# A change to a kernel

A Trainium2 kernel in raw Bass. Each change is traced through the code before it is run; then its result is given, and at the end why.

## The inputs

From the reference program:

~~~python
D_MODEL = 1024
BATCH = 1
SEQ = 512
DEPTH = 2
DEC_BATCH = 8
DEC_SEQ = 4
PAST_LEN = 2048
PAGE_SIZE = 128
N_EVEN = (DEPTH + 1) // 2
N_ODD = DEPTH // 2
D_SCONV = D_MODEL // 2
SCONV_W = 3
RET_HEADS = 4
RET_DK = (D_MODEL // 2) // RET_HEADS
RET_DV = RET_DK
RET_CHUNK = 128
ROPE_BASE = 10000.0
NSA_HEADS = 16
NSA_KV = 4
NSA_GROUP = NSA_HEADS // NSA_KV
NSA_DH = D_MODEL // NSA_HEADS
CMP_LEN = 32
CMP_STRIDE = 16
CMP_HIDDEN = 2 * NSA_DH
SLC_BLOCK = 64
SLC_TOPN = 16
WINDOW = 512
Q_BLOCK = 128
D_FF = 256 * ((8 * D_MODEL // 3 + 255) // 256)
FFN_W = 3
ALPHA = (2.0 * DEPTH) ** 0.25
BETA = (8.0 * DEPTH) ** -0.25
LN_EPS = 1e-5
NEG_INF = -1e30
FORCE_BONUS = 1e4
EVEN_SPLITS = [D_SCONV, D_SCONV, D_SCONV, RET_HEADS * RET_DK, RET_HEADS * RET_DK, RET_HEADS * RET_DV, RET_HEADS * RET_DV]
D_IN_EVEN = sum(EVEN_SPLITS)
D_MIX_EVEN = D_SCONV + RET_HEADS * RET_DV
ODD_SPLITS = [NSA_HEADS * NSA_DH] + [NSA_KV * NSA_DH] * 6 + [3 * NSA_HEADS]
~~~

The reference program's inputs, by name, type and shape:

~~~text
x_prompt: float32 [1, 512, 1024]
x_sample: float32 [8, 4, 1024]
state_sconv: float32 [1, 8, 2, 512]
state_ret: float32 [1, 8, 4, 128, 128]
cache_cmp_k: float32 [1, 160, 128, 4, 64]
cache_cmp_v: float32 [1, 160, 128, 4, 64]
cache_slc_k: float32 [1, 160, 128, 4, 64]
cache_slc_v: float32 [1, 160, 128, 4, 64]
cache_win_k: float32 [1, 8, 512, 4, 64]
cache_win_v: float32 [1, 8, 512, 4, 64]
state_ffn_conv: float32 [2, 8, 2, 2816]
page_table: int32 [8, 16]
w_in_even: float32 [1, 1024, 3584]
sconv_w: float32 [1, 3, 512]
sconv_b: float32 [1, 512]
ret_gn_g: float32 [1, 512]
w_out_even: float32 [1, 1024, 1024]
w_in_odd: float32 [1, 1024, 2608]
cmp_pe: float32 [1, 2, 32, 64]
cmp_w1: float32 [1, 2, 2048, 128]
cmp_w2: float32 [1, 2, 128, 64]
w_out_odd: float32 [1, 1024, 1024]
ln_mix_g: float32 [2, 1024]
ln_mix_b: float32 [2, 1024]
ffn_w_up: float32 [2, 1024, 5632]
ffn_conv_w: float32 [2, 3, 2816]
ffn_conv_b: float32 [2, 2816]
ffn_w_down: float32 [2, 2816, 1024]
ln_ffn_g: float32 [2, 1024]
ln_ffn_b: float32 [2, 1024]
~~~

## The kernel

This version passes the check below. Parts that the changes do not touch are left out, as marked.

~~~python
from contextlib import ExitStack
import numpy as np
import concourse.bass as bass
from concourse import mybir
F32 = mybir.dt.float32
F32R = mybir.dt.float32r
I32 = mybir.dt.int32
ALU = mybir.AluOpType
ACT = mybir.ActivationFunctionType
AX = mybir.AxisListType
MAP = 53080
D = 1024
SEQ, NB, NT = 512, 8, 4
# ... lines 14 to 23 left out
NC = PAST // 16
NCMP = NC - 1
# ... lines 26 to 28 left out
W = 512
# ... lines 30 to 43 left out
class Steps:
    def __init__(self, sem, names):
        self.sem, self.n = sem, len(names)
        self.index = {name: k for k, name in enumerate(names)}
    def at(self, name, r=0):
        return r * self.n + (self.index[name] + 1)
# ... lines 50 to 94 left out
    c["earlier"] = np.tile((j[None, :] < j[:, None]).astype(float).reshape(1, -1), (128, 1))
# ... lines 96 to 107 left out
def build(nc, A):
    ctx = ExitStack()
    with ctx:
        def sem(name):
            return ctx.enter_context(nc.semaphore(name))
        ptab = ctx.enter_context(nc.sbuf_tensor("ptab", [1, NB * NPG], I32))
        ps = ctx.enter_context(nc.psum_tensor("ps", [128, 8, 512], F32))
# ... lines 115 to 125 left out
        R = [place("x_parts", 0, BIG_AT, F32R), place("big_parts", BIG_AT, RING_AT, F32R),
             place("piece_parts", RING_AT, RING_AT + 4 * 1024, F32R), place("hidden_parts", SLOTS_AT, SLOTS_AT + FC * T, F32R),
             place("gates_w_low", GATES_AT, GATES_AT + WG, F32R), place("gates_w_high", GATES_AT + WG, REST_AT, F32R)]
# ... lines 129 to 160 left out
        chunk_hi = [v.rearrange("p (pg n) -> p pg n", n=32) for v in chunk_hi]
# ... lines 162 to 165 left out
        at = 0
# ... lines 167 to 173 left out
        at = 0
# ... lines 175 to 184 left out
        at = 0
# ... lines 186 to 265 left out
        RD = Steps(sem("rope_dve"), ["sin", "cos", "add"])
        RP = Steps(sem("ret_pe"), ["kT", "vT", "sc", "o", "kv"])
        RV = Steps(sem("ret_dve"), ["kn", "st", "qd", "state"])
        RA = Steps(sem("ret_act"), ["vn", "o"])
        SP_ = Steps(sem("rets_pe"), ["kT", "vT", "sc", "o"])
        SV = Steps(sem("rets_dve"), ["kn", "st", "qd", "vb"])
        SA = Steps(sem("rets_act"), ["vn", "o"])
# ... lines 273 to 276 left out
        ya = Steps(sem("conv_pool"), ["hist", "up", "us", "t0", "t1", "s1", "t2", "s2", "keep"])
# ... lines 278 to 292 left out
        fa = Steps(sem("ffn_act"), ["gelu"])
        fd = Steps(sem("ffn_dve"), ["c0", "c1", "c2"])
        fp = Steps(sem("ffn_pool"), ["in", "out"])
# ... lines 296 to 300 left out
        KVR = 8
# ... lines 302 to 328 left out
        growv = grow.rearrange("p (b w) -> p b w", b=3)
# ... lines 330 to 334 left out
        vcc = alloc(512, e).rearrange("p (b n) -> p b n", b=2)
        qb = alloc(256, e).rearrange("p (b g n) -> p b g n", b=2, g=2)
        pc = alloc(128, e)
        pj = alloc(136, e)
        score, rank_a, rank_b = alloc(NSLC), alloc(NSLC), alloc(NSLC)
        pt_all = alloc(23 * 128, e).rearrange("p (t n) -> p t n", t=23)
        cmpx = sc_s[:, 0:NSLC * NSLC].rearrange("p (m n) -> p m n", m=NSLC)
        assert e[0] <= raw_at + 3 * 1024, e[0] - raw_at
        pt_s = [pt_all[:, t, :] for t in range(16)]
        pt_w = [pt_all[:, 16 + t, :] for t in range(4)]
        pt_c, pt_fs, pt_fw = (pt_all[:, 20 + t, :] for t in range(3))
        def pt4(q):
            return pt_all[:, 4 * q:4 * q + 4, :].rearrange("p t n -> p (t n)")
        win_k = big[:, 8:12, 0:W].rearrange("p (b g) n -> p b g n", b=2)
        bs_s = [big[:, 16, 0:512], big[:, 19, 0:512]]
        hid_s = [big[:, 17, 0:512], big[:, 18, 0:512]]
        s_nm, s_sum, s_fac = soft[:, 20:23], soft[:, 23:26], soft[:, 26:29]
        tab_in = sem("tab_in")
        turn, turn_v, turn_a = sem("turn"), sem("turn_v"), sem("turn_a")
        slot_in = [sem(f"slot_in{s}") for s in range(4)]
        kv_store = sem("kv_store")
        NP = Steps(sem("prep_pe"), ["gate", "gT", "grow", "V0", "V1", "V2", "V3", "F", "k1", "v1", "k2", "v2"])
        NA = Steps(sem("prep_act"), ["sig", "V0", "V2", "C", "Bk", "hk", "Bv", "hv"])
        ND = Steps(sem("prep_dve"), ["C", "X", "gtok", "gm", "grow", "V1", "V3", "F", "ca0", "cb0", "prek", "ca1", "cb1", "prev", "kcc", "vcc"])
        U = range(8)
        QT = (3,3,1,1,0,0,2,2)
        LEAD = {"o": 2, "t": 1, "ta": 1}
        class Units:
            def __init__(self, names):
                self.sem = {k: sem(f"unit_{k}") for k in names.split()}
            def done(self, eng, name, R, u):
                eng.wait_ge(self.sem[name], R * 8 + (u + 1 + LEAD.get(name, 0)))
        UN = Units("s t o e ta dm mx rc fa p")
        CD = Steps(sem("cmp_dve"), ["mask0", "mx0", "sub0", "mask1", "mx1", "sub1", "sum0", "rc0", "fa0", "mul0",
                                    "sum1", "rc1", "fa1", "mul1"])
        cmp_zero, cmp_s, cmp_e, cmp_t, cmp_copy = (sem(n) for n in ("cmp_zero", "cmp_s", "cmp_e", "cmp_t", "cmp_copy"))
        half_of = [slice(0, 64), slice(64, 128)]
# ... lines 372 to 379 stand in the diff
        XQ = sem("qb_ready")
        win_in = sem("win_in")
        win_out = sem("win_out")
        smp_zero = sem("smp_zero")
        half_in = sem("half_in")
        x_whole, w1_hi, w1_lo = sem("x_whole"), sem("w1_hi"), sem("w1_lo")
        chunk_high, chunk_low, chunk_free = sem("chunk_high"), sem("chunk_low"), sem("chunk_free")
        CHUNKS = {"ck0": 0, "ck1": 8, "cv0": 16, "cv1": 24}
        def chunk_rows(v, name):
            sl = CHUNKS[name] // 8
            return v.rearrange("p (s n) -> p s n", s=4)[:, sl, :].rearrange("p (pg c n) -> p c pg n", pg=NPG, c=8)
        def page_numbers(eng, r, b, first=0, count=NPG, ahead=0):
            _, pages = nc.values_load_multi_w_load_instructions(ptab[0:1, bass.ds(r * 32 + (32 * ahead + b * NPG + first), count)],
                                                               engines=(eng.engine,), min_val=0, max_val=NPHYS - 1,
                                                               skip_runtime_bounds_check_because="a page table holds pages")
            return pages
        def load_pages(eng, cache, slot, pages, first=0, landed=None):
            for g, v in enumerate(pages):
                eng.dma_start(slots[:, slot, (first + g) * 256:(first + g + 1) * 256],
                              A[cache][bass.ds(v, 1), :, :].rearrange("a p n -> (a p) n")).then_inc(landed or slot_in[slot], 16)
        def key_pages(sp, r, last):
            def after(name):
                sp.wait_ge(XP.sem, XP.at(name, r))
                sp.sem_inc(turn, 1)
            half = NPG // 2
            for b in range(2):
                pages = page_numbers(sp, r, b)
                after(f"ck{b}")
                load_pages(sp, "slc_k", b, pages)
            if not last:
                pages = page_numbers(sp, r, 0, ahead=1)
                after("ss0")
                load_pages(sp, "cmp_k", 0, pages)
                pages = page_numbers(sp, r, 1, 0, half, ahead=1)
                after("ss1")
                load_pages(sp, "cmp_k", 1, pages)
            pages = page_numbers(sp, r, 1, 0, half)
            after("cv1")
# ... lines 418 to 442 left out
        def NSA_PE(pe, product):
# ... lines 444 to 507 left out
            pe.wait_ge(ND.sem, ND.at("vcc"))
# ... lines 509 to 560 left out
            pe.sem_inc(chunk_free, 4)
            pe.sem_inc(UN.sem["o"], LEAD["o"])
            pe.sem_inc(UN.sem["t"], LEAD["t"])
# ... lines 564 to 577 left out
            def pair(r):
                prev = not (isinstance(r, int) and r == 0)
                def compress(v, b, cs=range(8)):
                    name = ("ck0", "ck1", "cv0", "cv1")[2 * v + b]
                    dst = [ps[:, 2 * b + part, :].rearrange("p (g pg n) -> p pg g n", g=4, pg=NPG) for part in range(2)]
                    for c in cs:
                        n = 32 * r + (CHUNKS[name] + c + 1)
                        high = chunk_hi[c % 4].rearrange("p pg (g n) -> p pg g n", g=4)
                        low = chunk_rows(slots_low, name)[:, c, :, :].rearrange("p pg (g n) -> p pg g n", g=4)
                        wc = [slice((part * 8 + c) * 128, (part * 8 + c + 1) * 128) for part in range(2)]
                        pe.wait_ge(chunk_high, n)
                        for part in range(2):
                            pe.matmul(dst[part], w1_h[:, v, wc[part]], high, start=c == 0, stop=False)
                            pe.matmul(dst[part], w1_l[:, v, wc[part]], high, start=False, stop=False)
                        pe.wait_ge(chunk_low, n)
                        pe.matmul(dst[0], w1_h[:, v, wc[0]], low, start=False, stop=c == 7).then_inc(chunk_free, 1)
                        mm = pe.matmul(dst[1], w1_h[:, v, wc[1]], low, start=False, stop=c == 7)
                    if 7 in cs:
                        mm.then_inc(XP.sem, 1)
                if not prev:
                    pe.wait_ge(smp_zero, 3)
                    pe.wait_ge(w1_lo, 8)
                for b in range(2):
                    compress(0, b)
                for b in range(2):
                    pe.wait_ge(XA.sem, XA.at(f"h{b}", r))
                    hg = hid_s[b].rearrange("p (g h n) -> p g h n", g=2, h=2)
                    for g2 in range(2):
                        mm = pe.matmul(ps[64 * g2:64 * g2 + 64, 4, b * 256:b * 256 + 254].rearrange("p (g n) -> p g n", g=2),
                                       w2[:, 0, :], hg[:, :, g2, 0:NCMP], start=True, stop=True)
                    mm.then_inc(XP.sem, 1)
                    if b == 0:
                        compress(1, 0, range(4))
                compress(1, 0, range(4, 6))
                pe.wait_ge(XQ, 1 + r)
                pe.wait_ge(XD.sem, XD.at("kc1", r))
                for b in range(2):
                    for g in range(2):
                        mm = pe.matmul(ps[64 * b:64 * b + 64, 6, 0:NCMP], qb[:, b, g, :], kcc[:, b, g, 0:NCMP], start=g == 0, stop=g == 1)
                mm.then_inc(XP.sem, 1)
                compress(1, 0, range(6, 8))
                pe.wait_ge(XD.sem, XD.at("cp", r))
                pe.matmul(ps[:, 6, 128:128 + NCMP], K["heads_sum"], pc[:, 0:NCMP], start=True, stop=True).then_inc(XP.sem, 1)
# ... lines 621 to 627 stand in the diff
                    pe.wait_ge(slot_in[b], 256 * (2 + 2 * r))
                pages = [slots[:, b, :].rearrange("p (pg g n) -> p pg g n", pg=NPG, g=2) for b in range(2)]
                for t in (2, 3, 0, 1):
                    if t == 0:
                        values(0)
                        pe.wait_ge(XD.sem, XD.at("pre2", r))
                    for g in range(2):
                        for b in range(2):
                            pe.matmul(ps[64 * b:64 * b + 64, t, :].rearrange("p (pg n) -> p pg n", pg=4), qb[:, b, g, :],
                                      pages[b][:, 4 * t:4 * t + 4, g, :], start=g == 0, stop=g == 1)
                for b in range(2):
                    for g in range(2):
                        mm = pe.matmul(ps[64 * b:64 * b + 64, 4, 0:32], qb[:, b, g, :], big[:, KS + g, SEQ:T],
                                       start=g == 0, stop=g == 1)
                    mm.then_inc(XP.sem, 1)
# ... lines 643 to 649 stand in the diff
                for b in range(2):
                    p0 = slice(64 * b, 64 * b + 64)
                    for g in range(2):
                        mm = pe.matmul(ps[p0, 7, 256:288], qb[:, b, g, :], big[:, KW + g, SEQ:T], start=g == 0, stop=g == 1)
                mm.then_inc(XP.sem, 1)
                pe.wait_ge(XD.sem, XD.at("sv", r))
                compress(1, 1)
                pe.wait_ge(XD.sem, XD.at("pg", r))
                pe.transpose(ps[0:NCMP, 6, 256:384], pc[:, 0:NCMP], K["ident"]).then_inc(XP.sem, 1)
                pe.wait_ge(XD.sem, XD.at("sP", r))
                for q in range(4):
                    if q == 2:
                        pe.wait_ge(XD.sem, XD.at("wP", r))
                        for t in range(4):
                            pe.transpose(ps[:, 5, t * 128:(t + 1) * 128], sc_w[:, t * 128:(t + 1) * 128], K["ident"])
                        pe.transpose(ps[0:32, 4, 128:256], sc_w[:, 512:544], K["ident"]).then_inc(XP.sem, 1)
                        pe.wait_ge(XD.sem, XD.at("pre3", r))
                    for t in range(4):
                        k0 = (4 * q + t) * 128
                        mm = pe.transpose(ps[:, q, t * 128:(t + 1) * 128], sc_s[:, k0:k0 + 128], K["ident"])
                    if q == 3:
                        pe.wait_ge(XA.sem, XA.at("tc", r))
                        mm = pe.transpose(ps[0:32, 6, 384:512], sc_s[:, 2048:2080], K["ident"])
                    mm.then_inc(XP.sem, 1)
                pe.wait_ge(XA.sem, XA.at("tw", r))
                values(1)
                pe.wait_ge(XD.sem, XD.at("ts1", r))
                pe.wait_ge(XA.sem, XA.at("ts3", r))
                pe.wait_ge(XD.sem, XD.at("vc1", r))
                out = [ps[64 * b:64 * b + 64, 7, 0:256] for b in range(2)]
                mine = [slice(64 * b, 64 * b + 64) for b in range(2)]
                for b in range(2):
                    pe.matmul(out[b], pt_c[0:NCMP, mine[b]], vcc[0:NCMP, b, :], start=True, stop=False)
                for t in range(4):
                    for b in range(2):
                        wv = big[:, 12 + 2 * b + t // 2, (t % 2) * 256:(t % 2) * 256 + 256]
                        pe.matmul(out[b], pt_w[t][:, mine[b]], wv, start=False, stop=False)
# ... lines 687 to 692 left out
                for t in range(16):
                    for b in range(2):
                        mm = pe.matmul(out[b], pt_s[t][:, mine[b]], slots[:, 2 + b, t * 256:(t + 1) * 256],
                                       start=False, stop=t == 15)
                        if t == 15:
                            mm.then_inc(XP.sem, 1)
                pe.wait_ge(XD.sem, XD.at("pv", r))
                for g in range(2):
                    mm = pe.transpose(ps[:, 7, 256 + g * 128:384 + g * 128], sc_w[:, g * 128:(g + 1) * 128], K["ident"])
                mm.then_inc(XP.sem, 1)
# ... lines 703 to 705 left out
            pe.wait_ge(XD.sem, XD.at("ov", 3))
            product("out1", lambda k: (bigs[:, ATT_H + k, :], bigs[:, ATT_L + k, :]), lambda k: pe.wait_ge(att_lo, 1 + k // 4), shift=2)
        def NSA_ACT(act, take, hi):
# ... lines 709 to 715 left out
            for g in range(4):
                for par in range(2):
                    src = big[64 * (g % 2):64 * (g % 2) + 64, KVR + 2 + g // 2, 0:SEQ].rearrange("p (n c r) -> p r c n", c=8, r=2)
                    op = act.activation(c_p[64 * par:64 * par + 64, 1, :, g, :], src[:, par, :, :], ACT.Copy)
# ... lines 720 to 727 left out
            def q_copy(row, gp):
                act.activation(q_st[gp].unsqueeze(1), big[:, bass.ds(row, 1), 0:SEQ], ACT.Copy).then_inc(q_in, 1)
# ... lines 730 to 745 left out
            def round_(i, gp, last):
# ... lines 747 to 751 left out
                for u in U:
# ... lines 753 to 755 left out
                    if u == 3:
                        act.wait_ge(x_whole, R + 1)
                        act.activation(w1_h_pieces[:, bass.ds(R, 1), :], w1_pieces[:, bass.ds(R, 1), :], ACT.Copy).then_inc(w1_hi, 1)
                UN.done(act, "o", R, 7)
                act.sem_inc(turn_a, 1)
                act.activation(big[:, bass.ds(i + 4 * gp, 1), 0:SEQ], ps[:, 7, :].unsqueeze(1), ACT.Copy).then_inc(out_free, 1)
            act.wait_ge(ND.sem, ND.at("vcc"))
            q_copy(0, 0)
            act.sem_inc(out_free, 1)
            act.sem_inc(UN.sem["ta"], LEAD["ta"])
# ... lines 766 to 787 left out
            def pair(r):
                def first(c, between=()):
                    b = c % 2
                    act.wait_ge(XP.sem, XP.at(("ck0", "ck1", "cv0", "cv1")[c], r))
                    if c >= 2:
                        act.wait_ge(XD.sem, XD.at(f"pre{c - 2}", r))
# ... lines 794 to 796 left out
                    act.wait_ge(XD.sem, XD.at(f"pre{c}", r))
                    h = hid_s[b].rearrange("p (g n) -> p g n", g=4)[:, :, 0:NCMP]
# ... lines 799 to 803 left out
                high(r, "cv0", 0, 1, 2, 3)
                first(1)
                high(r, "cv0", 4, 5, 6, 7)
                high(r, "cv1", 0, 1)
                act.wait_ge(XD.sem, XD.at("cmx", r))
                act.activation(pc[:, 0:NCMP], ps[:, 6, 0:NCMP], ACT.Exp, bias=s_nm[:, 0:1], accum_out=s_sum[:, 0:1]).then_inc(XA.sem, 1)
                high(r, "cv1", 2, 3)
                first(2)
                high(r, "cv1", 4, 5)
                act.wait_ge(XD.sem, XD.at("smx", r))
                act.activation(sc_s, sc_s, ACT.Exp, bias=s_nm[:, 1:2], accum_out=s_sum[:, 1:2]).then_inc(XA.sem, 1)
                high(r, "cv1", 6)
                act.wait_ge(XD.sem, XD.at("wmx", r))
                act.activation(sc_w, sc_w, ACT.Exp, bias=s_nm[:, 2:3], accum_out=s_sum[:, 2:3]).then_inc(XA.sem, 1)
                high(r, "cv1", 7)
                first(3)
                act.wait_ge(XP.sem, XP.at("tc", r))
                act.activation(pt_c[0:NCMP, :], ps[0:NCMP, 6, 256:384], ACT.Copy).then_inc(XA.sem, 1)
                act.wait_ge(XP.sem, XP.at("tw", r))
                act.activation(pt4(4), ps[:, 5, :], ACT.Copy)
                act.activation(pt_fw[0:32, :], ps[0:32, 4, 128:256], ACT.Copy).then_inc(XA.sem, 1)
                act.wait_ge(XP.sem, XP.at("ts2", r))
                act.activation(pt4(2), ps[:, 2, :], ACT.Copy).then_inc(XA.sem, 1)
                act.wait_ge(XP.sem, XP.at("ts3", r))
# ... lines 828 to 831 left out
            act.wait_ge(XD.sem, XD.at("ov", 3))
# ... lines 833 to 837 left out
        def NSA_DVE(ve, take, lo):
            feed_in1(ve, lo, lambda i, q, scale: take("in1", i, q, scale) if q % 2 else None)
            ve.wait_ge(freed[0], SB["out1"])
            for g in range(4):
                for par in range(2):
                    src = big[64 * (g % 2):64 * (g % 2) + 64, KVR + g // 2, 0:SEQ].rearrange("p (n c r) -> p r c n", c=8, r=2)
                    op = ve.tensor_copy(c_p[64 * par:64 * par + 64, 0, :, g, :], src[:, par, :, :])
# ... lines 845 to 848 left out
            for h in range(2):
                for g2 in range(2):
                    ve.tensor_tensor(gate_c[:, h, 16 * g2:16 * g2 + 16].rearrange("p (q x) -> p q x", q=2),
                                     by_pair[:, 2 * h:2 * h + 2, 0, :, g2],
                                     K["cmp_valid"].rearrange("p (q n) -> p q n", q=4)[:, 2 * h:2 * h + 2, 0:1].to_broadcast([128, 2, 8]),
                                     ALU.mult)
# ... lines 855 to 858 left out
            ve.tensor_tensor(grow_m.rearrange("p b w t -> p b (w t)"), ps[:, 7, 0:96].rearrange("p (b t) -> p b t", b=3),
                             K["token_of_row"].unsqueeze(1).to_broadcast([128, 3, 32]), ALU.mult).then_inc(ND.sem, 1)
            ve.wait_ge(ND.sem, ND.at("gm"))
            ve.tensor_reduce(growv, grow_m, AX.X, ALU.add).then_inc(ND.sem, 1)
# ... lines 863 to 884 left out
            for h in range(2):
                ve.wait_ge(cmp_s, h + 1)
                mask = K["cmp_mask"].rearrange("p (q n) -> p q n", q=4)[:, 2 * h:2 * h + 2, :].unsqueeze(2).to_broadcast([128, 2, 8, 32])
# ... lines 888 to 892 left out
                ve.tensor_tensor(rows_c[:, h, :, :], rows_c[:, h, :, :], nmax_c[:, h, :].unsqueeze(2).to_broadcast([128, 32, 32]),
# ... lines 894 to 896 left out
            for h in range(2):
# ... lines 898 to 900 left out
                cmp(f"fa{h}", ve.tensor_tensor(rsum_c[:, h, :], rsum_c[:, h, :], gate_c[:, h, :], ALU.mult))
                ve.tensor_tensor(rows_c[:, h, :, :], rows_c[:, h, :, :], rsum_c[:, h, :].unsqueeze(2).to_broadcast([128, 32, 32]),
                                 ALU.mult).then_inc(CD.sem, 1)
            def a(R, u):
# ... lines 905 to 908 left out
                ve.tensor_tensor(d, d, K["causal"].unsqueeze(1).to_broadcast([128, 2, 128]), ALU.add).then_inc(UN.sem["dm"], 1)
                UN.done(ve, "dm", R, u)
                ve.tensor_reduce(nmax[:, br, :], ps[:, 2 * br:2 * br + 2, 0:n], AX.X, ALU.max, negate=True).then_inc(UN.sem["mx"], 1)
            def b(i, gp, u):
# ... lines 913 to 918 left out
                ve.tensor_tensor(fac[:, br, :].unsqueeze(1), fac[:, br, :].unsqueeze(1),
                                 gtok[:, qt, bass.ds(i + 4 * gp, 1), 2 * br:2 * br + 2], ALU.mult).then_inc(UN.sem["fa"], 1)
                UN.done(ve, "fa", R, u)
                for k in range(2):
                    pr = prob[:, br, 512 * k:512 * k + n]
                    op = ve.tensor_scalar(pr, pr, fac[:, br, k:k + 1], None, ALU.mult)
                op.then_inc(UN.sem["p"], 1)
            def round_(i, gp, last):
# ... lines 927 to 932 left out
                ve.tensor_tensor(w1_l_pieces[:, bass.ds(R, 1), :], w1_pieces[:, bass.ds(R, 1), :],
                                 as_f32(w1_h_pieces)[:, bass.ds(R, 1), :], ALU.subtract).then_inc(w1_lo, 1)
                if not last:
                    whole_row(R + 1)
            def whole_row(m):
                ve.tensor_tensor(x_rows[:, bass.ds(m, 1), :], as_f32(xhs)[:, bass.ds(m, 1), :], as_f32(xls)[:, bass.ds(m, 1), :],
                                 ALU.add).then_inc(x_whole, 1)
            def low(r, name, *cs):
                low_rows, rows = chunk_rows(slots_low, name), chunk_rows(span(F, SLOTS_AT, 4 * 4096), name)
                for c in cs:
                    ve.wait_ge(chunk_high, 32 * r + (CHUNKS[name] + c + 1))
                    ve.tensor_tensor(low_rows[:, c, :, :], rows[:, c, :, :], as_f32(chunk_hi[c % 4]), ALU.subtract).then_inc(chunk_low, 1)
            a(0, 0)
            a(0, 1)
            whole_row(0)
            with ve.Fori(0, 3) as i:
                round_(i, 0, False)
                round_(i, 1, False)
            round_(3, 0, False)
            round_(3, 1, True)
            low(0, "ck0", 0, 1, 2, 3)
            def pair(r, last):
                def pre(c):
                    b = c % 2
                    ve.wait_ge(XA.sem, XA.at(f"B{c}", r))
                    if c >= 2:
                        ve.wait_ge(XP.sem, XP.at(f"k2{b}", r))
                    ve.tensor_tensor(hid_s[b].rearrange("p (g n) -> p g n", g=4)[:, :, 0:NCMP],
                                     ps[:, 2 * b, :].rearrange("p (g n) -> p g n", g=4)[:, :, 0:NCMP],
                                     bs_s[b].rearrange("p (g n) -> p g n", g=4)[:, :, 1:NC], ALU.add).then_inc(XD.sem, 1)
                def step(name, op):
                    op.then_inc(XD.sem, 1)
                    ve.wait_ge(XD.sem, XD.at(name, r))
                low(r, "ck0", 4, 5, 6, 7)
                low(r, "ck1", 0, 1, 2, 3)
                pre(0)
                low(r, "ck1", 4, 5, 6, 7)
                low(r, "cv0", 0, 1, 2, 3)
                pre(1)
                low(r, "cv0", 4, 5)
                for b in range(2):
                    ve.wait_ge(XP.sem, XP.at("k21", r))
                    ve.tensor_copy(kcc[:, b, :, 0:NCMP], ps[:, 4, b * 256:b * 256 + 254].rearrange("p (g n) -> p g n", g=2)).then_inc(XD.sem, 1)
                low(r, "cv0", 6, 7)
                low(r, "cv1", 0)
                ve.wait_ge(XP.sem, XP.at("sc", r))
                ve.tensor_reduce(s_nm[:, 0:1], ps[:, 6, 0:NCMP], AX.X, ALU.max, negate=True).then_inc(XD.sem, 1)
                ve.wait_ge(XA.sem, XA.at("ce", r))
# ... lines 981 to 992 stand in the diff
                step("tri", ve.tensor_tensor(cmpx, cmpx, K["earlier"].rearrange("p (m n) -> p m n", m=NSLC), ALU.mult))
                step("r1", ve.tensor_reduce(rank_a, cmpx, AX.X, ALU.add))
                step("gt", ve.tensor_tensor(cmpx, other, own, ALU.is_gt))
# ... lines 996 to 1012 stand in the diff
                low(r, "cv1", 4, 5)
                ve.wait_ge(XP.sem, XP.at("ws", r))
                ve.tensor_tensor(sc_w[:, 0:32], ps[:, 5, 0:32], K["win_mask"], ALU.add)
                ve.tensor_copy(sc_w[:, 32:512], ps[:, 5, 32:512]).then_inc(XD.sem, 1)
                step("wf", ve.tensor_tensor(sc_w[:, 512:544].unsqueeze(1), ps[:, 7, 256:288].unsqueeze(1), fm, ALU.add))
                ve.tensor_reduce(s_nm[:, 2:3], sc_w, AX.X, ALU.max, negate=True).then_inc(XD.sem, 1)
                for k, (name, buf) in enumerate((("s", sc_s), ("w", sc_w))):
                    f = s_fac[:, 1 + k:2 + k]
                    ve.wait_ge(XA.sem, XA.at(name + "e", r))
                    step(name + "rc", ve.reciprocal(f, s_sum[:, 1 + k:2 + k]))
                    step(name + "fa", ve.tensor_tensor(f.unsqueeze(1), f.unsqueeze(1), growv[:, 1 + k:2 + k, bass.ds(r, 1)], ALU.mult))
                    ve.tensor_scalar(buf, buf, f, None, ALU.mult).then_inc(XD.sem, 1)
                    low(r, "cv1", 6 + k)
                pre(3)
                for q in range(2):
                    ve.wait_ge(XP.sem, XP.at(f"ts{q}", r))
                    ve.tensor_copy(pt4(q), ps[:, q, :]).then_inc(XD.sem, 1)
                values(1)
                if not last:
                    low(r + 1, "ck0", 0, 1, 2, 3)
                ve.wait_ge(XP.sem, XP.at("pv1", r))
                ve.tensor_copy(sc_w[:, 0:256], ps[:, 7, 0:256]).then_inc(XD.sem, 1)
                ve.wait_ge(XP.sem, XP.at("po", r))
                src = ps[:, 7, 256:512].rearrange("p (G b g h j t) -> p G b g h j t", G=2, b=2, g=2, h=2, j=4)
                for g in range(2):
                    for h in range(2):
                        dst = big[64 * h:64 * h + 64, 4 * g:4 * g + 4, bass.ds(SEQ + r * 8, 8)]
                        op = ve.tensor_copy(dst.rearrange("p j (b t) -> p b j t", b=2), src[64 * h:64 * h + 64, g, :, g, h, :, :])
                op.then_inc(XD.sem, 1)
            with ve.Fori(0, 3) as r:
                pair(r, False)
            pair(3, True)
            lo(PB["out1"], 0, None)
            for u in range(2):
                ve.wait_ge(att_hi, u + 1)
                ve.tensor_tensor(bigs[:, ATT_L + 4 * u:ATT_L + 4 * u + 4, :], big[:, 4 * u:4 * u + 4, :],
                                 as_f32(bigs[:, ATT_H + 4 * u:ATT_H + 4 * u + 4, :]), ALU.subtract).then_inc(att_lo, 1)
            lo(PB["out1"] + 1, 1, None)
        def NSA_POOL(po, stores, hist_store):
            po.wait_ge(ln_x, 16)
            po.dma_start(w1, A["w1"]).then_inc(w1_in, 16)
            po.wait_ge(freed[0], SB["out1"])
            po.wait_ge(freed[1], SB["out1"])
            po.dma_start(A["o_kv"], big[:, KVR:KVR + 12, :]).then_inc(kv_store, 16)
            po.memset(kcc_p, 0.0).then_inc(cmp_zero, 1)
            po.memset(hid_p, 0.0).then_inc(cmp_zero, 1)
            for b in range(NB):
                po.dma_start(A["o_win_k"][b, :, :, W - NT:W], big[:, KW:KW + 2, SEQ + b * NT:SEQ + b * NT + NT]).then_inc(kv_store, 16)
            po.wait_ge(ND.sem, ND.at("F"))
            for b in range(NB):
                po.dma_start(A["o_win_v"][b, W - NT:W, :], fresh_v[b * NT:b * NT + NT, 1, :]).then_inc(kv_store, 16)
            po.wait_ge(kv_store, 16 * (1 + 2 * NB))
            po.wait_ge(out_free, 9)
            po.wait_ge(tab_in, 16)
            po.memset(qb, 0.0).then_inc(smp_zero, 1)
            po.memset(pj, 0.0).then_inc(smp_zero, 1)
            po.wait_ge(smp_zero, 2)
            po.sem_inc(smp_zero, 1)
            def pair(r):
                prev = not (isinstance(r, int) and r == 0)
                pages = page_numbers(po, r, 0)
                if prev:
                    po.wait_ge(XP.sem, XP.at("pv1", r - 1))
                    po.wait_ge(win_out, 128 * r)
                for g in range(2):
                    for h in range(2):
                        src = big[64 * h:64 * h + 64, 4 * g:4 * g + 4, bass.ds(SEQ + r * 8, 8)].rearrange("p j (b t) -> p b j t", b=2)
                        c0 = g * 32 + h * 16
                        op = po.tensor_copy(qb[64 * h:64 * h + 64, :, g, c0:c0 + 16].rearrange("p b (j t) -> p b j t", j=4), src)
                op.then_inc(XQ, 1)
# ... lines 1083 to 1095 stand in the diff
                for b in range(2):
                    po.dma_start(A["o_win_k"][bass.ds(r * 2 + b, 1), :, :, 0:W - NT].rearrange("a p g n -> (a p) g n"),
                                 win_k[:, b, :, NT:W]).then_inc(win_out, 16)
                    ov = A["o_win_v"][bass.ds(r * 2 + b, 1), :, :]
                    wv = big[:, 12 + 2 * b:14 + 2 * b, 0:512]
                    po.dma_start(ov[:, 0:124, :].rearrange("a p n -> (a p) n"), wv[NT:128, 0, 0:256]).then_inc(win_out, 16)
                    po.dma_start(ov[:, 124:252, :].rearrange("a p n -> (a p) n"), wv[:, 0, 256:512]).then_inc(win_out, 16)
                    po.dma_start(ov[:, 252:508, :].rearrange("a (t p) n -> p (a t) n", t=2),
                                 wv[:, 1, :].rearrange("p (t n) -> p t n", t=2)).then_inc(win_out, 16)
                pages = page_numbers(po, r, 1, NPG // 2, NPG // 2)
                po.wait_ge(XP.sem, XP.at("cv1", r))
                po.sem_inc(turn_v, 1)
                load_pages(po, "slc_v", 3, pages, NPG // 2)
            pair(0)
            with po.Fori(1, 4) as r:
                pair(r)
            po.wait_ge(win_out, 128 * 4)
            po.wait_ge(XQ, 4)
            return stores
        block = ctx.enter_context(nc.Block())
        @block.sync
        def _(sp):
            def piece(n, s, src, size):
                if not (isinstance(n, int) and n < 4):
                    sp.wait_ge(w_lo, n - 3)
                sp.dma_start(raw[s][:, 0:size], src).then_inc(w_in[s], 16)
            def stream(name, first=False):
                w = A["w_" + name]
                count = dict((g[0], g[1]) for g in GEMMS)[name]
                if name.startswith("down"):
                    with sp.Fori(0, 2) as i:
                        for q in range(12):
                            m, part = q // 3, q % 3
                            size = (8, 8, 6)[part] * 128
                            piece(PB[name] + i * 12 + q, q % 4,
                                  w[bass.ds(i * 4 + m, 1), :, part * 1024:part * 1024 + size].rearrange("m p n -> (m p) n"), size)
                    return
                start = 0
# ... lines 1134 to 1140 left out
                if name == "out1":
                    piece(PB[name], 0, w[0], 1024)
                    sp.wait_ge(XD.sem, XD.at("ov", 3))
# ... lines 1144 to 1146 left out
                with sp.Fori(start, count // 4) as i:
                    for s in range(4):
                        piece(PB[name] + i * 4 + s, s, w[bass.ds(i * 4 + s, 1), :, :].rearrange("m p n -> (m p) n"), 1024)
# ... lines 1150 to 1373 left out
        def _(act):
# ... lines 1375 to 1379 left out
            def take_even(name, i, s, scale=1.0):
                act.wait_ge(pieces, PB[name] + i * 4 + (s + 1))
                act.activation(half2(big[:, bass.ds(i * 4 + s, 1), :]), pset(0), ACT.Copy, scale=scale).then_inc(freed[0], 1)
# ... lines 1383 to 1487 left out
            def ffn(layer):
# ... lines 1489 to 1500 left out
                def gelu(jb, u, peeled):
# ... lines 1502 to 1511 left out
                    act.activation(bigs[:, bass.ds(j, 1), :], big[:, 22 + u:23 + u, :], ACT.Copy).then_inc(hid_hi, 1)
# ... lines 1513 to 1529 left out
        def _(ve):
# ... lines 1531 to 1534 left out
            def take_odd(name, i, s, scale=None):
                ve.wait_ge(pieces, PB[name] + i * 4 + (s + 1))
                dst = big[:, bass.ds(i * 4 + s, 1), :].rearrange("p a (h t) -> p (a h) t", h=2)
                if scale is None:
                    ve.tensor_copy(dst, pset(1)).then_inc(freed[1], 1)
                else:
                    ve.tensor_scalar(dst, pset(1), scale, None, ALU.mult).then_inc(freed[1], 1)
# ... lines 1542 to 1550 left out
            def rope_gap(n):
# ... lines 1552 to 1554 left out
                ve.tensor_tensor(half(rope_t), ps[:, 4 + 2 * (n % 2):6 + 2 * (n % 2), 0:HT], half(K["rope_sin"]),
                                 ALU.mult).then_inc(RD.sem, 1)
                ve.tensor_tensor(big[:, n, :], big[:, n, :], K["rope_cos"], ALU.mult).then_inc(RD.sem, 1)
                ve.wait_ge(RD.sem, RD.at("cos", n))
                ve.tensor_tensor(big[:, n, :], big[:, n, :], rope_t, ALU.add).then_inc(RD.sem, 1)
            def scores_gap(c):
# ... lines 1561 to 1564 left out
                ve.tensor_tensor(by_head(k_nat), by_head(ps[:, 4, :]),
                                 K["kdec"].unsqueeze(2).to_broadcast([128, RH, 128]), ALU.mult).then_inc(RV.sem, 1)
                ve.wait_ge(RP.sem, RP.at("sc", c))
                ve.tensor_tensor(s_dec, ps[:, 6, :], K["decay"], ALU.mult).then_inc(RV.sem, 1)
                ve.tensor_tensor(by_head(q_dec), big[:, QZ:QZ + 4, tok], by_head(K["qdec"]), ALU.mult).then_inc(RV.sem, 1)
            def state_gap(c):
# ... lines 1571 to 1575 left out
                for h in range(RH):
                    hs = slice(h * 128, h * 128 + 128)
                    op = ve.scalar_tensor_tensor(out=state[:, hs], in0=state[:, hs], scalar=float(gam[h]),
                                                 in1=ps[:, 4, hs], op0=ALU.mult, op1=ALU.add)
                op.then_inc(RV.sem, 1)
            def sample_scores_gap():
                ve.wait_ge(SP_.sem, SP_.at("kT"))
                ve.tensor_tensor(k_nat[0:32, :].rearrange("p (h n) -> p h n", h=RH), ps[0:32, 4, :].rearrange("p (h n) -> p h n", h=RH),
                                 K["kdec_s"][0:32, :].unsqueeze(2).to_broadcast([32, RH, 128]), ALU.mult).then_inc(SV.sem, 1)
                ve.wait_ge(SP_.sem, SP_.at("sc"))
                ve.tensor_tensor(s_dec[0:32, 0:128], ps[0:32, 6, 0:128], K["decay_s"][0:32, :], ALU.mult).then_inc(SV.sem, 1)
                ve.tensor_tensor(q_dec[:, 0:128].rearrange("p (h n) -> p h n", h=RH), big[:, QZ:QZ + 4, SEQ:T],
                                 K["qdec_s"].rearrange("p (h n) -> p h n", h=RH), ALU.mult).then_inc(SV.sem, 1)
            def spread_values(h):
                if h >= 2:
                    ve.wait_ge(kv_s, 2 * h - 2)
                ve.tensor_tensor(v_blk[h % 2][0:32, :].rearrange("p (b e) -> p b e", b=NB),
                                 v_nat[0:32, h * 128:(h + 1) * 128].unsqueeze(1).to_broadcast([32, NB, 128]),
                                 K["seq_of"][0:32, :].unsqueeze(2).to_broadcast([32, NB, 128]), ALU.mult).then_inc(SV.sem, 1)
            def new_states(n):
# ... lines 1596 to 1599 left out
                ve.scalar_tensor_tensor(out=st, in0=st, scalar=float(gam4[h]),
                                        in1=ps[:, 4 + n % 3, :].rearrange("p (b e) -> p b e", b=4),
                                        op0=ALU.mult, op1=ALU.add).then_inc(st_s, 1)
# ... lines 1603 to 1606 left out
            def head_norm(c):
# ... lines 1608 to 1612 left out
                ve.tensor_tensor(o, o, sd, ALU.mult).then_inc(GN["nrm"], 1)
# ... lines 1614 to 1616 left out
                for h in range(RH):
                    op = ve.scalar_tensor_tensor(out=big[:, QZ + h, GN_TOK[c]], in0=big[:, QZ + h, GN_TOK[c]], scalar=K["gn_g"][:, h:h + 1],
                                                 in1=big[:, GZ + h, GN_TOK[c]], op0=ALU.mult, op1=ALU.mult)
# ... lines 1620 to 1676 left out
            def norm(r, name):
                pp = 3 if name.startswith("down") else 1
                shift = ln_row(r, 3)
                def first_rows(m):
                    ve.wait_ge(pieces, PB[name] + (m + 1) * pp)
                    whole = x_rows if r == 2 else as_f32(xhs)
                    ve.scalar_tensor_tensor(out=half(y[:, m, :]), in0=half(whole[:, m, :]), scalar=float(ALPHA), in1=pset(m),
                                            op0=ALU.mult, op1=ALU.add).then_inc(freed[m], 1)
                    ve.wait_ge(freed[m], SB[name] + 1)
                    if r == 2:
                        ve.sem_inc(ln_first, 1)
                        return
                    ve.scalar_tensor_tensor(out=y[:, m, :], in0=as_f32(xls[:, m, :]), scalar=float(ALPHA), in1=y[:, m, :],
                                            op0=ALU.mult, op1=ALU.add).then_inc(ln_first, 1)
                def shifted(m):
                    if r == 2:
                        ve.scalar_tensor_tensor(out=y[:, m, :], in0=x_rows[:, m, :], scalar=float(ALPHA), in1=shift,
                                                op0=ALU.mult, op1=ALU.subtract).then_inc(ln_w, 1)
                        ve.wait_ge(ln_w, 12 * r + 2 * (m - 2) + 1)
                        ve.sem_inc(ln_w, 1)
                        return
                    ve.scalar_tensor_tensor(out=y[:, m, :], in0=as_f32(xls[:, m, :]), scalar=float(ALPHA), in1=shift,
                                            op0=ALU.mult, op1=ALU.subtract).then_inc(ln_w, 1)
                    ve.wait_ge(ln_w, 12 * r + 2 * (m - 2) + 1)
                    ve.scalar_tensor_tensor(out=y[:, m, :], in0=as_f32(xhs[:, m, :]), scalar=float(ALPHA), in1=y[:, m, :],
                                            op0=ALU.mult, op1=ALU.add).then_inc(ln_w, 1)
# ... lines 1703 to 1727 left out
                for m in range(KC + 1):
                    if m < KC:
# ... lines 1730 to 1733 left out
                        ve.scalar_tensor_tensor(out=y[:, m, :], in0=y[:, m, :], scalar=K["ln_g"][:, 8 * r + m:8 * r + m + 1],
                                                in1=ln_row(r, 1), op0=ALU.mult, op1=ALU.mult).then_inc(ln_nrm, 1)
# ... lines 1736 to 1744 left out
            def ffn(layer):
# ... lines 1746 to 1748 left out
                def row(jb, u, peeled):
                    j = jb * 2 + u
                    a, c = ffn_a[:, u, :], ffn_c[:, u, 0:CO]
                    w = cw[:, bass.ds(j, 1), :].rearrange("p a w -> p (a w)")
# ... lines 1753 to 1757 left out
                    ve.tensor_scalar(c, a[:, 0:CO], w[:, 0:1], w[:, 3:4], ALU.mult, ALU.add).then_inc(fd.sem, 1)
                    for q in (1, 2):
                        ve.wait_ge(fd.sem, fd.at(f"c{q - 1}", j + base))
                        ve.scalar_tensor_tensor(out=c, in0=a[:, q:q + CO], scalar=w[:, q:q + 1], in1=c,
                                                op0=ALU.mult, op1=ALU.add).then_inc(fd.sem, 1)
# ... lines 1763 to 1766 left out
                    ve.tensor_tensor(half(h), half(ffn_g[:, u, :]), pset(1), ALU.mult).then_inc(freed[1], 1)
                    ve.wait_ge(hid_hi, j + base + 1)
                    ve.tensor_tensor(hid_l[:, bass.ds(j, 1), :], h.unsqueeze(1), as_f32(bigs[:, bass.ds(j, 1), :]),
# ... lines 1770 to 1785 left out
        def _(po):
# ... lines 1787 to 1793 left out
            for c in range(4):
# ... lines 1795 to 1801 left out
                po.tensor_tensor(conv_u[:, 2:SO], C_[:, 0:SEQ], H_[:, 0:SEQ], ALU.mult).then_inc(ya.sem, 1)
                po.tensor_tensor(us[:, :, 2:6], sample(C_), sample(H_), ALU.mult).then_inc(ya.sem, 1)
                po.wait_ge(ya.sem, ya.at("us", c))
                po.tensor_scalar(conv_c[:, 0:CO], conv_u[:, 0:CO], sw[:, c, 0:1], sw[:, c, 3:4], ALU.mult, ALU.add).then_inc(ya.sem, 1)
                for q in (1, 2):
                    po.tensor_scalar(conv_d[:, 0:CO], conv_u[:, q:q + CO], sw[:, c, q:q + 1], None, ALU.mult).then_inc(ya.sem, 1)
# ... lines 1808 to 1815 left out
            for c in range(4):
                po.wait_ge(ya.sem, ya.at("s2", c))
                po.wait_ge(freed[c % 2], 13 + c // 2)
                po.tensor_tensor(big[:, HZ + c, :], big[:, CZ + c, :], big[:, BZ + c, :], ALU.mult).then_inc(conv_y, 1)
# ... lines 1820 to 1846 left out
            def ffn(layer, stores):
# ... lines 1848 to 1856 left out
                def row(jb, u, peeled):
# ... lines 1858 to 1862 left out
                    po.tensor_copy(s[:, :, 0:2], ffn_hist[:, bass.ds(j, 1), :, :].rearrange("p a b w -> p (a b) w")).then_inc(fp.sem, 1)
                    po.wait_ge(freed[0], SB[name] + j + 1)
                    fo = ffn_out[:, bass.ds(j, 1), :]
# ... lines 1866 to 1895 left out
def kernel(**inputs):
    import concourse.bacc as bacc
    from concourse.bass_utils import run_bass_kernel_spmd
    I = {k: np.asarray(v) for k, v in inputs.items()}
# ... lines 1900 to 1951 left out
    R = run_bass_kernel_spmd(nc, [arrays], core_ids=[0]).results[0]
    R = {n: np.asarray(R["out_" + n]) for n in OUTS}
# ... lines 1954 to 1965 left out
    wv = R["o_win_v"].reshape(1, NB, W, 4, 64)
    out = [yT[None, :SEQ], yT[SEQ:].reshape(NB, NT, D), sp_[None], ss[None], ret_p[None], ret_s[None],
           p[0], p[1], p[2], p[3], s[0], s[1], s[2], s[3], p[4], p[5], wk, wv,
           np.stack([ff[0][0], ff[1][0]]), np.stack([ff[0][1], ff[1][1]])]
    return tuple(np.ascontiguousarray(o) for o in out)
~~~

## The check

Each version is built for the chip and then run in the instruction-level simulator with its race detector on. The run must end, and the outputs must be finite and agree with the reference within bounds. A version can fail by a data race, a semaphore race, a deadlock, NaN or inf, wrong values, a read of memory that it has not written, or a refusal by the build. The simulator fills memory that was never written with NaN and refuses most reads of bytes that still belong to an earlier tile.

## Change 1, to the kernel above

~~~diff
--- before.py
+++ after.py
@@ -372,8 +372,8 @@
         q_in, out_free = sem("q_in"), sem("out_free")
         XP = Steps(sem("smp_pe"), ["ck0", "ck1", "k20", "k21", "sc", "cv0", "J", "v20", "ss0", "ss1", "ws", "cv1",
                                    "tc", "ts0", "ts1", "tw", "ts2", "ts3", "v21", "pv0", "pv1", "po"])
-        XD = Steps(sem("smp_dve"), ["pre0", "pre1", "kc0", "kc1", "cmx", "crc", "cp", "pre2", "pj", "im", "sc1", "sc2",
-                                    "eq", "tri", "r1", "gt", "r2", "rk", "mk", "cf", "pg", "vc0", "sv", "sf", "smx",
+        XD = Steps(sem("smp_dve"), ["pre0", "pre1", "kc0", "kc1", "cmx", "crc", "cp", "pj", "im", "sc1", "sc2", "pre2",
+                                    "eq", "tri", "r1", "gt", "r2", "rk", "mk", "sv", "cf", "pg", "vc0", "sf", "smx",
                                     "wv", "wf", "wmx", "src", "sfa", "sP", "wrc", "wfa", "wP", "pre3", "ts0", "ts1", "vc1",
                                     "pv", "ov"])
         XA = Steps(sem("smp_act"), ["B0", "h0", "B1", "h1", "ce", "B2", "h2", "se", "we", "B3", "h3", "tc", "tw", "ts2", "ts3"])
@@ -621,7 +621,7 @@
                 def values(b):
                     pe.wait_ge(XA.sem, XA.at(f"h{2 + b}", r))
                     for g in range(4):
-                        mm = pe.matmul(ps[0:NCMP, 5, b * 256 + g * 64:b * 256 + g * 64 + 64], hid_s[b][:, g * 128:g * 128 + NCMP],
+                        mm = pe.matmul(ps[0:NCMP, 7 - 2 * b, b * 256 + g * 64:b * 256 + g * 64 + 64], hid_s[b][:, g * 128:g * 128 + NCMP],
                                        w2[:, 1, :], start=True, stop=True)
                     mm.then_inc(XP.sem, 1)
                 for b in range(2):
@@ -643,7 +643,6 @@
                 pe.wait_ge(win_in, 96 * (1 + r))
                 if prev:
                     pe.wait_ge(XD.sem, XD.at("ov", r - 1))
-                pe.wait_ge(XD.sem, XD.at("vc0", r))
                 for g in range(2):
                     for b in range(2):
                         pe.matmul(ps[64 * b:64 * b + 64, 5, :], qb[:, b, g, :], win_k[:, b, g, :], start=g == 0, stop=g == 1)
@@ -981,12 +980,12 @@
                 step("crc", ve.reciprocal(s_fac[:, 0:1], s_sum[:, 0:1]))
                 ve.tensor_scalar(pc[:, 0:NCMP], pc[:, 0:NCMP], s_fac[:, 0:1], None, ALU.mult).then_inc(XD.sem, 1)
                 low(r, "cv1", 1, 2)
-                pre(2)
                 ve.wait_ge(XP.sem, XP.at("J", r))
                 step("pj", ve.tensor_copy(pj[:, 1:1 + NCMP], ps[:, 6, 128:128 + NCMP]))
                 step("im", ve.tensor_reduce(score, pj[:, 0:132].rearrange("p (m n) -> p m n", n=4), AX.X, ALU.add))
                 step("sc1", ve.tensor_tensor(score, score, pj[:, 4:136].rearrange("p (m n) -> p m n", n=4)[:, :, 0], ALU.add))
                 step("sc2", ve.tensor_tensor(score, score, K["bonus"], ALU.add))
+                pre(2)
                 other = score.unsqueeze(1).to_broadcast([128, NSLC, NSLC])
                 own = score.unsqueeze(2).to_broadcast([128, NSLC, NSLC])
                 step("eq", ve.tensor_tensor(cmpx, other, own, ALU.is_equal))
@@ -996,17 +995,17 @@
                 step("r2", ve.tensor_reduce(rank_b, cmpx, AX.X, ALU.add))
                 step("rk", ve.tensor_tensor(rank_a, rank_a, rank_b, ALU.add))
                 step("mk", ve.tensor_scalar(rank_a, rank_a, TOPN - 0.5, NEG, ALU.is_gt, ALU.mult))
-                step("cf", ve.tensor_copy(s_fac[:, 0:1].unsqueeze(1), growv[:, 0:1, bass.ds(r, 1)]))
-                ve.tensor_scalar(pc[:, 0:NCMP], pc[:, 0:NCMP], s_fac[:, 0:1], None, ALU.mult).then_inc(XD.sem, 1)
                 def values(b):
                     ve.wait_ge(XP.sem, XP.at(f"v2{b}", r))
-                    ve.tensor_copy(vcc[0:NCMP, b, :], ps[0:NCMP, 5, b * 256:b * 256 + 256]).then_inc(XD.sem, 1)
-                low(r, "cv1", 3)
-                values(0)
+                    ve.tensor_copy(vcc[0:NCMP, b, :], ps[0:NCMP, 7 - 2 * b, b * 256:b * 256 + 256]).then_inc(XD.sem, 1)
                 ve.wait_ge(XP.sem, XP.at("ss1", r))
                 ve.tensor_tensor(sc_s[:, 0:2048].rearrange("p (m n) -> p m n", n=64),
                                  ps[:, 0:4, :].rearrange("p k (m n) -> p (k m) n", n=64),
                                  rank_a[:, 0:32].unsqueeze(2).to_broadcast([128, 32, 64]), ALU.add).then_inc(XD.sem, 1)
+                low(r, "cv1", 3)
+                step("cf", ve.tensor_copy(s_fac[:, 0:1].unsqueeze(1), growv[:, 0:1, bass.ds(r, 1)]))
+                ve.tensor_scalar(pc[:, 0:NCMP], pc[:, 0:NCMP], s_fac[:, 0:1], None, ALU.mult).then_inc(XD.sem, 1)
+                values(0)
                 fm = K["fresh_mask"].rearrange("p (w t) -> p w t", w=4)[:, bass.ds(r, 1), :]
                 step("sf", ve.tensor_tensor(sc_s[:, 2048:2080].unsqueeze(1), ps[:, 4, 0:32].unsqueeze(1), fm, ALU.add))
                 ve.tensor_reduce(s_nm[:, 1:2], sc_s, AX.X, ALU.max, negate=True).then_inc(XD.sem, 1)
@@ -1083,13 +1082,15 @@
                 load_pages(po, "cmp_v", 2, pages)
                 load_pages(po, "cmp_v", 3, page_numbers(po, r, 1))
                 pages = page_numbers(po, r, 0)
-                po.wait_ge(XP.sem, XP.at("cv0", r))
+                po.wait_ge(XP.sem, XP.at("k21", r))
                 po.sem_inc(turn_v, 1)
                 for b in range(2):
                     po.dma_start(win_k[:, b, :, :], A["win_k"][bass.ds(r * 2 + b, 1), :, :, :].rearrange("a p g n -> (a p) g n")).then_inc(win_in, 16)
                     for q in range(2):
                         po.dma_start(big[:, 12 + 2 * b + q, 0:512].rearrange("p (t n) -> p t n", t=2),
                                      A["win_v"][bass.ds(r * 2 + b, 1), 2 * q:2 * q + 2, :, :].rearrange("a t p n -> p (a t) n")).then_inc(win_in, 16)
+                po.wait_ge(XP.sem, XP.at("cv0", r))
+                po.sem_inc(turn_v, 1)
                 load_pages(po, "slc_v", 2, pages)
                 po.wait_ge(win_in, 96 * (r + 1))
                 po.sem_inc(turn_v, 1)
~~~

### Trace

1. Hunks in order.
- XD list: `pre2` moves after `sc2`; `sv` moves before `cf`.
- PE `values(b)`: output bank becomes `7 - 2 * b`, so bank 7 columns 0:256 for b=0 and bank 5 columns 256:512 for b=1.
- PE: the wait on `XD.at("vc0", r)` before the window scores is removed.
- DVE: `pre(2)` moves after `sc2`.
- DVE: the `ss1` wait and `sv` addition move ahead of `low(cv1,3)`, `cf`, `pg` and `values(0)`; `vcc` is copied from the new banks.
- Pool: the window loads wait on `k21` instead of `cv0`; a `cv0` wait with one more `turn_v` increment precedes the `slc_v` load.

2. Does the XD list still match DVE issue order? Issue gives pre0, pre1, kc0, kc1, cmx, crc, cp, pj, im, sc1, sc2, pre2, eq, tri, r1, gt, r2, rk, mk, sv, cf, pg, vc0, sf, smx. The new list gives pre0=1, cp=7, pj=8, pre2=12, mk=19, sv=20, cf=21, pg=22, vc0=23, sf=24, smx=25. It agrees; the names are only permuted, so later pairs keep the same stride.

3. Can moving `pre(2)` close a cycle? `pj` needs `J`; PE issues `J` after `cp` and cv0, neither needing `pre2`. PE then scores t=2,3 into banks 2 and 3, and `values(0)` waits for `h2`, for which ACT waits on `pre2`. DVE reaches `pre2` without `v20` or `ss1`. Bank 0 is rewritten by t=0 only after `pe.wait_ge(XD.sem, XD.at("pre2", r))`. No cycle.

4. Is the early `sv` safe? It overwrites `cmpx` storage in `sc_s`; `step("r2", ...)` and `step("mk", ...)` have waited for the last reader and for `rank_a`. `compress(1,1)` reuses banks 2 and 3 after `sv`, exactly the read that must end. `smx` reads `sc_s` after the `cf` and `sf` steps, whose counts exceed `sv`. `pg` still precedes the `pc` transpose by its wait. Closed.

5. Do DVE and ACT still progress? `low(cv1,3)` needs ACT's chunk 3, which precedes `first(2)` in ACT order; its buffer was freed by cv0 chunk 7, before `J`. Chunks 4 and 5 need PE's cv1 chunks 0 and 1, released after `sv`. PE reaches that wait after `ws`, with no DVE step beyond `pre2` needed in this pair. No deadlock appears.

6. Who used bank 7 before `values(0)`? For r=0, ACT's last output copy adds the ninth `out_free`; Pool waits `out_free, 9` before supplying `smp_zero` 3, and PE waits for that. For r=1 to 3, `pv` and `ov` of r-1 read bank 7. PE's `ov` wait stands after `values(0)`, but PE waits earlier for `kc1` of r, a later count on the same DVE semaphore. The new write is ordered after those reads.

7. Who touches bank 7 after `v20`? DVE reads `ps[0:NCMP, 7, 0:256]` in `values(0)`, ending in `vc0`. PE, after `ss1`, waits `win_in` and, for r>0, `ov` of r-1, scores into bank 5, then writes `ps[p0, 7, 256:288]` for the fresh window keys. Is that write ordered with the `vc0` read? The only `vc0` wait was removed. PE's next DVE wait is `sv`, after the bank-7 write and before `vc0` anyway. In the other direction, DVE waits `ss1` and `v20` before its copy; its `ws` wait is later, after `smx` and `low(cv1,4,5)`. So neither order is enforced, for any r from 0 to 3.

8. Do disjoint columns save it? Columns 0:256 and 256:288 lie in one 2 KiB bank, and both accesses cover the same partition quadrants. The Trainium skill, on PSUM, says TensorE writing and VectorE reading one bank and quadrant at once raises a collision even at disjoint columns. The kernel guards this elsewhere: PE waits for ACT's `tc` before writing bank 6 columns 384:512 beside the 256:384 read. Nothing closes step 7.

9. Is the bank 5 side sound? `values(1)` still waits `tw`, and `vc1` precedes the output products. Window scores into bank 5 follow the previous pair's `vc1` by `ov`. `vcc` for b=0 is covered by the later `vc1` wait.

10. Are the earlier window loads safe? They overwrite rows 8:16, columns 0:512. The pair starts behind `pv1` and `win_out` of the previous pair; pair 0 is behind the `kv_store` and `out_free` waits. Nothing printed between `k21` and `cv0` reads those rows. Readers of `turn_v` are not printed; that count stays open.

11. Numbers and liveness hold in the printed lines. The expected failure is the unordered bank-7 pair: PE's fresh-window write against DVE's `vc0` copy. Actual overlap depends on `win_in` and DVE timing, which leaves some chance of a pass, but the missing order holds in every pair. A bank conflict reported as a data race is forecast.

Verdict before the run: it fails with a data race (chance of passing: 27 in 100).

### Result

The version failed with a data race.

~~~text
PsumBankConflict: PSUM bank conflict (core 0): DVE READ(ps) and the earlier PE WRITE(ps) both use PSUM bank 7, partitions 0-31, and nothing orders them: the earlier instruction is PE instruction #7270 and engine DVE is only synchronized with PE instructions through #7264.
Prior Instruction I-7124 :  PE Matmult out=[dt.float32@ps_set+3840:[[4096, 64], [1, 32]]] in=[dt.float32@big_49_set+9760:[[15232, 128], [1, 32]], dt.float32@ring_50_set+3712:[[8192, 128], [1, 64]]] start_tensor_calc=False stop_tensor_calc=True tile_size=(128, 64) tile_position=(0, 0) 
Current Instruction I-13135 : DVE TensorCopy wait:S[smp_pe]>=R[DVE_tmp_13132] out=[dt.float32@ring_50_set+3136:[[8192, 127], [1, 256]]] in=[dt.float32@ps_set+3584:[[4096, 127], [1, 256]]]  update:S[smp_dve]++1
~~~

## Trying a fix

Step 7 found it: I-7124 is PE's `ps[p0, 7, 256:288]` write (3840 = 7 * 512 + 256), I-13135 DVE's `vcc` copy from 3584. Removing the `vc0` wait exposed them. PE needs it just before that write; bank-5 scores stay free.

~~~diff
--- before.py
+++ after.py
@@ -647,4 +647,5 @@
                     for b in range(2):
                         pe.matmul(ps[64 * b:64 * b + 64, 5, :], qb[:, b, g, :], win_k[:, b, g, :], start=g == 0, stop=g == 1)
+                pe.wait_ge(XD.sem, XD.at("vc0", r))
                 for b in range(2):
                     p0 = slice(64 * b, 64 * b + 64)
~~~

The wait orders both fresh-window matmul groups after the bank-7 copy. DVE reaches `vc0` using `ss1`, `v20` and cv1 chunk 3, all supplied before PE stops there, so no cycle appears. The later `sv` wait becomes redundant. No count changes. Remaining risk lies in unprinted readers of `turn_v`, which gained an increment, and in the earlier window loads over unprinted uses of those rows; both seem modest. Chance of passing: 87 in 100.

The patched version passed the check.

The pass confirms that the restored order removes the report and that the pair ends without deadlock; the patched version was not run on a chip. It cures the fault. It gives up overlap of the copy with the fresh-window matmuls. It also holds `compress(1, 1)`, next in PE order, behind `vc0` (23) instead of `sv` (20), and in the old order `sv` itself came after `cf`, `pg` and `vc0`, so the lead that the early `sv` gave `compress(1, 1)` is lost. Restoring the wait before the bank-5 scores would also order the pair, but would hold those too. The hunks passed together; none was tested alone.

## Why change 1 failed

The deciding rule is in the Trainium skill's PSUM page: two engines may not use one bank and quadrant at the same time, disjoint columns included. Before change 1 the products sat in bank 5, and PE waited for `vc0` ahead of both window writes. By that page a chip raises the collision error when the two overlap, and the reader mostly gets wrong data; that overlap was not run.

The trace in hindsight. Steps 7 and 8 decided it, and both hold. The timing reservation in step 11 did not matter, since the checker objects to missing order.

Step 10 left the `turn_v` count open because no reader of it is printed. The patched version keeps the same Pool increments, the earlier window loads, the same banks and the early `sv`, and passes the check. That settles those doubts for the simulator only; on a chip they are not run.

To carry over. When a matmul result moves to another PSUM bank, or a wait on its evacuating copy is dropped, list every access that an engine other than the copying one makes to the same bank and quadrants, disjoint columns included. Find the wait that orders each against the copy.
